# A change to a kernel

A Trainium2 kernel in Tile. Each change is traced through the code before it is run; then its result is given, and at the end why.

## The inputs

From the reference program:

~~~python
D_MODEL = 1024
BATCH = 1
SEQ = 256
DEPTH = 1
HEAD_DIM = 64
N_GROUPS = 4
GROUP_WIDTH = D_MODEL // N_GROUPS
H_FOX = GROUP_WIDTH // HEAD_DIM
H_DIFF = GROUP_WIDTH // HEAD_DIM
DIFF_QK_DIM = HEAD_DIM // 2
H_DSA = GROUP_WIDTH // HEAD_DIM
H_IDX = 4
D_IDX = 64
K_SEL_MAX = 256
CONV_CH = GROUP_WIDTH
CONV_WIDTH = 31
Q_BLOCK = 128
NUM_BUCKETS = 32
MAX_DISTANCE = 128
N_BIAS_HEADS = H_DIFF + H_DSA
N_EXPERTS = 32
TOP_K = 4
D_FF = D_MODEL
SWIGLU_LIMIT = 7.0
SWIGLU_ALPHA = 1.702
FORGET_BIAS_INIT = 4.0
DEEPNORM_ALPHA = (2 * DEPTH) ** 0.25
DEEPNORM_BETA = (8 * DEPTH) ** -0.25
LN_EPS = 1e-5
IN_WIDTHS = (GROUP_WIDTH, GROUP_WIDTH, GROUP_WIDTH, H_FOX,
             GROUP_WIDTH, GROUP_WIDTH, GROUP_WIDTH,
             GROUP_WIDTH, GROUP_WIDTH, GROUP_WIDTH, H_IDX * D_IDX, D_IDX, H_IDX,
             2 * CONV_CH)
N_IN = sum(IN_WIDTHS)
SPLIT_POINTS = tuple(sum(IN_WIDTHS[:i + 1]) for i in range(len(IN_WIDTHS) - 1))
V_SLOTS = (2, 6, 9)
F_SLOT = 3
~~~

The reference program's inputs, by name, type and shape:

~~~text
x: float32 [1, 256, 1024]
rel_bias: float32 [32, 8]
w_in: float32 [1, 1024, 3144]
forget_b: float32 [1, 4]
diff_lambda: float32 [1, 4, 32]
diff_norm_g: float32 [1, 64]
conv_w: float32 [1, 31, 256]
conv_b: float32 [1, 256]
conv_ln_g: float32 [1, 256]
conv_ln_b: float32 [1, 256]
w_out: float32 [1, 1024, 1024]
ln1_g: float32 [1, 1024]
ln1_b: float32 [1, 1024]
router_w: float32 [1, 1024, 32]
router_b: float32 [1, 32]
w_gu: float32 [1, 32, 1024, 2048]
b_gu: float32 [1, 32, 2048]
w_down: float32 [1, 32, 1024, 1024]
b_down: float32 [1, 32, 1024]
ln2_g: float32 [1, 1024]
ln2_b: float32 [1, 1024]
~~~

## The kernel

This version passes the check below. Parts that the changes do not touch are left out, as marked.

~~~python
import math
from contextlib import ExitStack
import numpy as np
import concourse.bass as bass
import concourse.tile as tile
from concourse import mybir
from concourse.bass import ds
import concourse._compat as _compat
def _warn_once_fixed(msg, *args, **kwargs):
    pass
_compat.warn_once_per_call_stack = _warn_once_fixed
_compat.log.warn_once_per_call_stack = _warn_once_fixed
try:
    bass.log.warn_once_per_call_stack = _warn_once_fixed
except Exception:
    pass
F32 = mybir.dt.float32
F32R = mybir.dt.float32r
I32 = mybir.dt.int32
AF = mybir.ActivationFunctionType
OP = mybir.AluOpType
AX = mybir.AxisListType
PSUM = bass.MemoryType.PSUM
PE, DVE, ACT, SP = (mybir.EngineType.PE, mybir.EngineType.DVE, mybir.EngineType.Activation,
                    mybir.EngineType.SP)
L, D, E, SLOTS = 256, 1024, 32, 32
ALPHA = 2 ** 0.25
EPS = 1e-5
LAMBDA_INIT = 0.8 - 0.6 * math.exp(0.0)
NEG = -1e30
BIG = 3e38
RING = 16
SLOT = 2048
KEEP = 6
CT = 16
WARM = 8
WARM3 = 8
WARM4 = 2
LARGE = 5
UPS = ((0, 2), (2, 4), (4, 8))
DOWNS = ((0, 1), (2, 3))
_W = (256, 256, 256, 4, 256, 256, 256, 256, 256, 256, 256, 64, 4, 512)
_N = ("fq", "fk", "fv", "ff", "dq", "dk", "dv", "sq", "sk", "sv", "iq", "ik", "iw", "cu")
_OFF = {n: (sum(_W[:i]), w) for i, (n, w) in enumerate(zip(_N, _W))}
CHUNKS = (("iq",), ("ik", "iw", "ff"), ("cu", 0), ("cu", 1), ("dq",), ("dk",), ("dv",), ("sq",), ("sk",), ("sv",),
          ("fq",), ("fk",), ("fv",))
def _cols(c):
    if len(c) == 2:
        o = _OFF[c[0]][0] + 256 * c[1]
        return [(o, 256)]
    return [_OFF[n] for n in c]
CW = [sum(w for _, w in _cols(c)) for c in CHUNKS]
NWI = len(CHUNKS)
_STAY = [("ident", 128), ("ones", 128), ("strict", 128), ("iota", 128), ("krow", 32), ("kcol", 2), ("sigma", 32),
         ("rep", 128), ("qmask", 4), ("half", 1), ("g1", 8), ("b1", 8)]
_FIRST = [("tri", 128), ("tri1", 128), ("causal", 256), ("hmask", 2), ("fb", 4), ("rb", 32), ("lam", 128), ("dng", 1),
          ("cw", 62), ("cb", 2), ("clg", 2), ("clb", 2), ("rw", 256)]
PK, PKW = {}, []
for _i, _l in enumerate((_STAY, _FIRST)):
    _o = 0
    for _n, _w in _l:
# ... lines 62 to 64 left out
SIGMA = [0, 13, 25, 17, 8, 19, 4, 18, 24, 6, 16, 7, 15, 3, 21, 11, 10, 1, 26, 22, 28, 5, 14, 20, 2, 23, 9, 27, 12, 29, 30, 31]
NPASS = [-(-min(L, 4 * L // max(1, _r)) // 32) for _r in SIGMA]
def _buckets():
    n = np.arange(L)
    nf = np.maximum(n, 1).astype(np.float32)
    large = 16 + (np.log(nf / np.float32(16)) / np.float32(math.log(128 / 16)) * np.float32(16)).astype(np.int32)
    return np.where(n < 16, n, np.minimum(large, 31))
def layout(x, rel_bias, w_in, forget_b, diff_lambda, diff_norm_g, conv_w, conv_b, conv_ln_g, conv_ln_b,
           w_out, ln1_g, ln1_b, router_w, router_b, w_gu, b_gu, w_down, b_down, ln2_g, ln2_b):
    f = np.float32
    A = {}
    A["xt"] = np.ascontiguousarray(x[0].T.reshape(8, 128, L).transpose(1, 0, 2))
    A["xs"] = np.ascontiguousarray(x[0].reshape(2, 128, D).transpose(1, 0, 2))
    for i, c in enumerate(CHUNKS):
        w = np.concatenate([w_in[0][:, o:o + n] for o, n in _cols(c)], axis=1)
        A[f"wi{i}"] = np.ascontiguousarray(w.reshape(8, 128, CW[i]).transpose(1, 0, 2)).reshape(128, 8 * CW[i])
# ... lines 81 to 91 left out
    P = {}
# ... lines 93 to 97 left out
    P["causal"] = np.where(k[None] <= i[:, None] + 128, 0.0, NEG).astype(f)
    P["ones"] = P["tri1"] = np.ones((128, 128), f)
    e = np.arange(E)
    key = np.where(e < 1, 1e5, -e)
# ... lines 102 to 108 left out
    P["fb"] = np.broadcast_to(forget_b, (128, 4))
    P["rb"] = np.broadcast_to(router_b, (128, 32))
    P["lam"] = np.broadcast_to(diff_lambda.reshape(1, 128), (128, 128))
    P["dng"] = np.tile(diff_norm_g[0], 2)[:, None]
    P["cw"] = conv_w[0].T.reshape(2, 128, 31).transpose(1, 0, 2).reshape(128, 62)
    for n, a in (("cb", conv_b), ("clg", conv_ln_g), ("clb", conv_ln_b)):
        P[n] = a[0].reshape(2, 128).T
    P["g1"] = ln1_g[0].reshape(8, 128).T
    P["b1"] = ln1_b[0].reshape(8, 128).T
    P["rw"] = router_w[0].reshape(8, 128, 32).transpose(1, 0, 2).reshape(128, 256)
    for n, l in (("pk0", _STAY), ("pk1", _FIRST)):
        A[n] = np.ascontiguousarray(np.concatenate([np.asarray(P[m], f) for m, _ in l], axis=1))
# ... lines 121 to 125 left out
def body(ctx, tc, nc, A, out, dbg=None):
    pk_p = ctx.enter_context(tc.tile_pool(name="pk", bufs=1))
    ring = ctx.enter_context(tc.tile_pool(name="ring", bufs=1))
    ps = ctx.enter_context(tc.tile_pool(name="ps", bufs=1, space=PSUM))
    ctx.enter_context(tc.manual_schedule())
    free_slots = list(range(RING))
    V, S, T, G = nc.vector, nc.scalar, nc.tensor, nc.gpsimd
    def dump(name, t):
        if dbg and name in dbg:
            nc.sync.dma_start(dbg[name], t)
    def bank(tag, shape, name=None):
        return ps.tile(shape, F32, name=name or tag, tag=tag)
    srcs = [(A[f"wi{i}"], 8 * CW[i]) for i in range(NWI)] + [(A["wo"][c], SLOT) for c in range(4)]
    srcs += [(A["we"][0, c], SLOT) for c in range(12)]
    tiles, fixed, where = [], {}, {}
    def slot(name="s", stay=False):
        i = free_slots.pop(0)
        t = fixed.get(i)
        if t is None:
            t = ring.tile([128, SLOT], F32, name=f"{name}{len(where)}", tag=f"w{i}")
            if stay:
                fixed[i] = t
        where[id(t)] = i, t
        return t
    def prefetch(keep, most=32):
        while len(free_slots) > keep and len(tiles) < min(len(srcs), most):
            src, w = srcs[len(tiles)]
            t = slot("w", len(tiles) >= NWI + 4)
            nc.sync.dma_start(t[:, :w], src)
            tiles.append(t)
    def free(*ts, keep=KEEP):
        free_slots.extend(where[id(t)][0] for t in ts)
        prefetch(keep)
    pk = [pk_p.tile([128, PKW[0]], F32, name="pk0")]
    def par(n, m=None):
        i, o, w = PK[n]
        return pk[i][:, o:o + (m or w)]
    ident = par("ident")
    bgs = [pk_p.tile([128, 512], F32, name=f"bg{i}") for i in range(2)]
    bd = pk_p.tile([128, 256], F32, name="bd")
    R1 = pk_p.tile([128, 2, 32], F32, name="R1")
    gates = pk_p.tile([128, 2, 32], F32, name="gates")
    fe = ExitStack()
    fp = fe.enter_context(tc.tile_pool(name="fe", bufs=1))
    fw = fe.enter_context(tc.tile_pool(name="few", bufs=2))
    xt = fp.tile([128, 8, L], F32, name="xt", tag="xt")
    xhl = [slot(), slot()]
    xh, xl = [t.rearrange("p (k n) -> p k n", k=8) for t in xhl]
    t5 = fp.tile([128, 8, L], F32, name="t5", tag="t5")
    tiles.append(slot("w"))
    for k in range(0, 8, 2):
        nc.sync.dma_start(xt[:, k:k + 2], A["xt"][:, k:k + 2])
        nc.sync.dma_start(tiles[0][:, k * 256:k * 256 + 512], A["wi0"][:, k * 256:k * 256 + 512])
    prefetch(KEEP, 3)
    pk.append(fp.tile([128, PKW[1]], F32, name="pk1"))
    for i in range(2):
        nc.sync.dma_start(pk[i], A[f"pk{i}"])
    prefetch(KEEP, 6)
    nc.sync.dma_start(t5, A["t5"])
    prefetch(KEEP)
    nc.scalar.dma_start(bd, A["bd"])
    def warm(tag, n, t=ident):
        p = bank(tag, [128, 128], "warm")
        for _ in range(n):
            T.matmul(p, t, t, start=True, stop=True)
    zero = fp.tile([128, 128], F32, name="zero", tag="sg")
    V.memset(zero, 0.0)
    warm("b7", WARM, zero)
    def rsqrt(t):
        G.tensor_tensor(t, t, par("half").to_broadcast(list(t.shape)), op=OP.pow)
    def R(t):
        return t.bitcast(F32R)
    def split(hi, lo, src):
        S.activation(R(hi), src, AF.Copy)
        V.tensor_tensor(R(lo), src, hi, op=OP.subtract)
    def mm3(o, l, r, first, last):
        for i, (x, y) in enumerate(((0, 0), (0, 1), (1, 0))):
            T.matmul(o, R(l[x]), R(r[y]), start=first and i == 0, stop=last and i == 2)
    for a in (0, 4):
        split(xh[:, a:a + 4], xl[:, a:a + 4], xt[:, a:a + 4])
    W, hi = {}, {}
    def view(t, c):
        return t[:, :8 * CW[c] if c < NWI else SLOT].rearrange("p (k n) -> p k n", k=8 if c < NWI else 2)
    def prep_hi(c):
        hi[c] = [slot("h")]
        S.activation(R(view(hi[c][0], c)), view(tiles[c], c), AF.Copy)
    def prep_lo(c, eng=V):
        hi[c].append(slot("l"))
        W[c] = [view(t, c) for t in hi[c]]
        eng.tensor_tensor(R(W[c][1]), view(tiles[c], c), W[c][0], op=OP.subtract)
        free(tiles[c], keep=KEEP)
    def prep(c, eng=V):
        prep_hi(c)
        prep_lo(c, eng)
    def done(c, keep=KEEP):
        free(*hi.get(c, [tiles[c]]), keep=keep)
    def projT(c, tag, rows=(128, 128)):
        p = bank(tag, [128, len(rows), L], "pj")
        for b, n in enumerate(rows):
            for k in range(8):
                o = slice(b * 128, b * 128 + n)
                if c in W:
                    mm3(p[:n, b], [w[:, k, o] for w in W[c]], (xh[:, k], xl[:, k]), k == 0, k == 7)
                else:
                    T.matmul(p[:n, b], view(tiles[c], c)[:, k, o], xt[:, k], start=k == 0, stop=k == 7)
        return p
    def projR(c, p, tbs=(0, 1)):
        for tb in tbs:
            s = slice(tb * 128, tb * 128 + 128)
            for k in range(8):
                mm3(p[:, tb], (xh[:, k, s], xl[:, k, s]), [w[:, k] for w in W[c]], k == 0, k == 7)
    def evac(name, p, scale=1.0, tag=None):
        t = fp.tile([128, 2, 256], F32, name=name, tag=tag or name)
        S.activation(t, p, AF.Copy, scale=scale)
        return t
    mx = fp.tile([128, 4, 2, 4], F32, name="mx")
    sm = fp.tile([128, 4, 2, 4], F32, name="sm")
    def soft(gi, qb, srcs_, biases):
        kl = 128 * (qb + 1)
        Pt = fw.tile([128, 4, L], F32, name="Pt", tag="Pt", bufs=3)
        m = mx[:, gi, qb]
        s = sm[:, gi, qb]
        for i in range(4):
            V.tensor_tensor_reduce(Pt[:, i, :kl], srcs_[i], biases[i], 1.0, -BIG, OP.add, OP.max, m[:, i:i + 1])
        V.tensor_scalar(m, m, -1.0, None, op0=OP.mult)
        for i in range(4):
            S.activation(Pt[:, i, :kl], Pt[:, i, :kl], AF.Exp, bias=m[:, i:i + 1], accum_out=s[:, i:i + 1])
        return Pt, s
    def soft64(gi, qb, pp, biasf):
        return soft(gi, qb, [pp(h) for h in range(4)], [biasf(h) for h in range(4)])
    def norm64(Ps, qb):
        kl = 128 * (qb + 1)
        Pt, s = Ps
        V.reciprocal(s, s)
        for h in range(4):
            V.tensor_scalar(Pt[:, h, :kl], Pt[:, h, :kl], s[:, h:h + 1], None, op0=OP.mult)
        return Pt
    def scores64(q, k, qb, tags, extra=None):
        kl = 128 * (qb + 1)
        p = [bank(t, [128, 2, kl], "sc") for t in tags]
        for h in range(4):
            r = slice(64 * (h % 2), 64 * (h % 2) + 64)
            T.matmul(p[h % 2][:, h // 2], q[r, h // 2, qb * 128:qb * 128 + 128], k[r, h // 2, :kl], start=True,
                     stop=extra is None)
            if extra is not None:
                extra(p[h % 2][:, h // 2], h, qb)
        return lambda h: p[h % 2][:, h // 2]
    def transp(P, qb, PT, tags):
        if qb == 0:
            p = bank(tags[0], [128, 4, 128], "tp")
            for h in range(4):
                T.transpose(p[:, h], P[:, h, :128], ident)
            S.activation(PT[:, :, 0], p, AF.Copy)
        else:
            for hp in range(2):
                p = bank(tags[hp], [128, 2, 2, 128], "tp")
                for a in range(2):
                    for kb in range(2):
                        T.transpose(p[:, a, kb], P[:, 2 * hp + a, kb * 128:kb * 128 + 128], ident)
                S.activation(PT[:, 2 * hp:2 * hp + 2, 1:3], p, AF.Copy)
    def pt_tile():
        t = slot()
        return t, t[:, :1536].rearrange("p (h b n) -> p h b n", h=4, b=3)
    def pv(PT, v, tag):
        py = bank(tag, [128, 2, L], "py")
        for h in range(4):
            r = slice(64 * (h % 2), 64 * (h % 2) + 64)
            T.matmul(py[r, h // 2], v[:, 0, 64 * h:64 * h + 64], PT[:, h, 0:2], start=True, stop=False)
            T.matmul(py[r, h // 2, 128:], v[:, 1, 64 * h:64 * h + 64], PT[:, h, 2], start=False, stop=True)
        return py
    w = view(tiles[0], 0)
    ps0 = [bank(f"b{b}", [128, L], "pj") for b in range(2)]
    for k in range(8):
        for b in range(2):
            T.matmul(ps0[b], w[:, k, b * 128:b * 128 + 128], xt[:, k], start=k == 0, stop=k == 7)
    done(0)
    prep(2)
    iq = fp.tile([128, 2, L], F32, name="iq", tag="q1")
    for b in range(2):
        S.activation(iq[:, b], ps0[b], AF.Copy)
    p = projT(1, "b7", (72,))
    done(1)
    ik = fp.tile([128, L], F32, name="ik")
    iwT = fp.tile([8, L], F32, name="iwT")
    S.activation(iwT, p[64:72, 0], AF.Copy)
    S.activation(ik[0:64], p[0:64, 0], AF.Copy)
    S.activation(ik[64:128], p[0:64, 0], AF.Copy)
    prep(3)
    pa = projT(2, "b6")
    done(2)
    p = bank("b0", [128, 2, 8], "iw")
    for tb in range(2):
        T.transpose(p[:, tb], iwT[:, tb * 128:tb * 128 + 128], ident[0:8, 0:8])
    p1 = [bank(f"b{2 + a}", [128, 2, L], "is") for a in range(2)]
    p0 = [bank(f"b{4 + a}", [128, 2, 128], "is") for a in range(2)]
    for qb in (1, 0):
        for h in range(4):
            r = slice(64 * (h % 2), 64 * (h % 2) + 64)
            T.matmul((p1 if qb else p0)[h % 2][:, h // 2], iq[r, h // 2, qb * 128:qb * 128 + 128],
                     ik[r, :128 * (qb + 1)], start=True, stop=True)
    prep(4, G)
    iw16 = fp.tile([128, 2, 4], F32, name="iw16")
    lf = fp.tile([128, 2, 4], F32, name="lf")
    V.tensor_scalar(iw16, p[:, :, 0:4], 1.0 / 16, None, op0=OP.mult)
    V.tensor_tensor(lf, p[:, :, 4:8], par("fb")[:, None, :].to_broadcast([128, 2, 4]), op=OP.add)
    rel = pk_p.tile([128, 2, 2, L], F32, name="rel", tag="z")
    rel0 = fp.tile([128, 2, 2, 128], F32, name="rel0", tag="q2")
    for a in range(2):
        S.activation(rel[:, a], p1[a], AF.Relu)
    for a in range(2):
        S.activation(rel0[:, a], p0[a], AF.Relu)
    isc = {}
    for qb, r in ((1, rel), (0, rel0)):
        kl = 128 * (qb + 1)
        sc = fp.tile([128, L], F32, name=f"isc{qb}")[:, :kl]
        mask = par("causal")[:, L - kl:]
        for h in range(4):
            V.scalar_tensor_tensor(sc, r[:, h % 2, h // 2], iw16[:, qb, h:h + 1], mask if h == 0 else sc,
                                   op0=OP.mult, op1=OP.add)
        isc[qb] = sc
    def topk(qb, r0, r1):
        sc = isc[qb]
        for r in range(r0, r1):
            m8 = fw.tile([128, 8], F32, name="m8", tag="m8")
            V.max(m8, sc)
            V.match_replace(sc, m8, sc, -BIG)
        if r1 == 8:
            V.tensor_scalar(sc, sc, -2e38, NEG, op0=OP.is_gt, op1=OP.mult)
    lt = fp.tile([128, 2, 32], F32, name="lt")
    lam4 = par("lam").rearrange("p (a b c) -> p a b c", a=2, b=2)
    V.tensor_tensor(lt, lam4[:, :, 0], lam4[:, :, 1], op=OP.mult)
    ls = fp.tile([128, 2], F32, name="ls")
    V.tensor_reduce(ls, lt, AX.X, OP.add)
    nlf = fp.tile([128, 2, 4], F32, name="nlf")
    V.tensor_scalar(nlf, lf, -1.0, None, op0=OP.mult)
    V.tensor_tensor(lf, lf, nlf, op=OP.min)
    S.activation(ls, ls, AF.Exp)
    S.activation(lf, lf, AF.Exp)
    S.activation(lf, lf, AF.Ln, bias=1.0)
    pg = projT(3, "b7")
    done(3)
    prep(5, G)
    cga = fp.tile([128, 2, 30 + L], F32, name="cga", tag="cga")
    G.memset(cga[:, :, :30], 0.0)
    sg = fp.tile([128, 2, L], F32, name="sg", tag="sg")
    S.activation(sg, pg, AF.Sigmoid)
    V.tensor_tensor(cga[:, :, 30:], pa, sg, op=OP.mult)
    cv = [fp.tile([128, 2, L], F32, name=f"cv{i}") for i in range(2)]
    cw = par("cw").rearrange("p (b j) -> p b j", b=2)
    prod = fp.tile([128, 2, L], F32, name="prod", tag="sg")
    def conv_pool(j0, j1):
        for j in range(j0, j1):
            o = prod if j else cv[0]
            G.tensor_tensor(o, cga[:, :, j:j + L], cw[:, :, j:j + 1].to_broadcast([128, 2, L]), op=OP.mult)
            if j:
                G.tensor_tensor(cv[0], cv[0], prod, op=OP.add)
    def conv_vec(j0, j1):
        for j in range(j0, j1):
            for b in range(2):
                x, w = cga[:, b, j:j + L], cw[:, b, j:j + 1]
                if j == CT:
                    V.tensor_scalar(cv[1][:, b], x, w, par("cb")[:, b:b + 1], op0=OP.mult, op1=OP.add)
                else:
                    V.scalar_tensor_tensor(cv[1][:, b], x, w, cv[1][:, b], op0=OP.mult, op1=OP.add)
    conv_pool(0, CT)
    prep(6)
    V.scalar_tensor_tensor(nlf, nlf, 0.0, lf, op0=OP.max, op1=OP.add)
    nlam = fp.tile([128, 1], F32, name="nlam")
    V.tensor_tensor(nlam, ls[:, 1:2], ls[:, 0:1], op=OP.subtract)
    V.tensor_scalar(nlam, nlam, -LAMBDA_INIT, None, op0=OP.add)
    dng = fp.tile([128, 1], F32, name="dng")
    V.tensor_scalar(dng, par("dng"), 1.0 - LAMBDA_INIT, None, op0=OP.mult)
    prep(7)
    p = projT(4, "b0")
    done(4)
    dq = evac("dq", p, 32 ** -0.5, "q2")
    prep(8)
    topk(1, 0, 4)
    p = projT(5, "b1")
    done(5)
    dk = evac("dk", p, tag="k2")
    def scores_diff(qb):
        kl = 128 * (qb + 1)
        p = [bank(f"b{2 + a}", [128, 2, kl], "ds") for a in range(4)]
        for hp in range(2):
            for a in range(4):
                r = slice(32 * a, 32 * a + 32)
                T.matmul(p[a][:, hp], dq[r, hp, qb * 128:qb * 128 + 128], dk[r, hp, :kl], start=True, stop=True)
        return p
    def soft_diff(ds_, qb, hp):
        kl = 128 * (qb + 1)
        return soft(1 + 2 * hp, qb, [ds_[a][:, hp] for a in range(4)],
                    [t5[:, 2 * hp + a // 2, L - kl:] for a in range(4)])
    Pdt = slot()
    Pd = [Pdt[:, 512 * qb:512 + 1024 * qb].rearrange("p (h n) -> p h n", h=4) for qb in range(2)]
    def norm_diff(Ps, qb, hp):
        kl = 128 * (qb + 1)
        Pt, s = Ps
        V.reciprocal(s, s)
        s2 = s.rearrange("p (h m) -> p h m", m=2)[:, :, 1]
        V.tensor_scalar(s2, s2, nlam, None, op0=OP.mult)
        for j in range(2):
            d = Pd[qb][:, 2 * hp + j]
            V.tensor_scalar(d, Pt[:, 2 * j, :kl], s[:, 2 * j:2 * j + 1], None, op0=OP.mult)
            V.scalar_tensor_tensor(d, Pt[:, 2 * j + 1, :kl], s[:, 2 * j + 1:2 * j + 2], d, op0=OP.mult, op1=OP.add)
    prep(9)
    ds_ = scores_diff(1)
    prep_hi(10)
    p = bank("b0", [128, 2, 256], "pr")
    projR(6, p)
    done(6)
    dv = evac("dv", p)
    d10 = soft_diff(ds_, 1, 0)
    d11 = soft_diff(ds_, 1, 1)
    topk(1, 4, 8)
    topk(0, 0, 8)
    dbias = [fp.tile([128, 4, 128], F32, name="dbias0"), t5[:, 4:8]]
    for qb in (0, 1):
        kl = 128 * (qb + 1)
        for h in range(4):
            G.tensor_tensor(dbias[qb][:, h], t5[:, 4 + h, L - kl:], isc[qb], op=OP.add)
    prep_lo(10)
    p = projT(7, "b1")
    done(7)
    sq = evac("sq", p, 0.125, "q1")
    norm_diff(d10, 1, 0)
    norm_diff(d11, 1, 1)
    prep_hi(11)
    p = projT(8, "b0")
    done(8)
    sk = evac("sk", p)
    ds_ = scores_diff(0)
    d00 = soft_diff(ds_, 0, 0)
    d01 = soft_diff(ds_, 0, 1)
    prep_lo(11)
    p = bank("b1", [128, 2, 256], "pr")
    projR(9, p)
    done(9)
    sv = evac("sv", p, tag="k2")
    prep_hi(12)
    norm_diff(d00, 0, 0)
    f1 = scores64(sq, sk, 1, ("b6", "b7"))
    norm_diff(d01, 0, 1)
    p = projT(10, "b0")
    done(10)
    fq = evac("fq", p, 0.125, "q2")
    f0 = scores64(sq, sk, 0, ("b2", "b3"))
    s1 = soft64(2, 1, f1, lambda h: dbias[1][:, h])
    prep_lo(12)
    s0 = soft64(2, 0, f0, lambda h: dbias[0][:, h])
    p = projT(11, "b1")
    done(11)
    fk = evac("fk", p)
    PTt, PT = pt_tile()
    transp(Pd[1], 1, PT, ("b4", "b5"))
    transp(Pd[0], 0, PT, ("b2",))
    P1 = norm64(s1, 1)
    P0 = norm64(s0, 0)
    prep_hi(13)
    prep_lo(13, G)
    conv_vec(CT, CT + 13)
    p = bank("b0", [128, 2, 256], "pr")
    projR(12, p, (0,))
    py = pv(PT, dv, "b5")
    free(Pdt, PTt)
    y2 = fp.tile([128, 2, L], F32, name="y2", tag="sg")
    S.activation(y2, py, AF.Square)
    projR(12, p, (1,))
    done(12)
    free(*xhl)
    pm = bank("b4", [128, 8], "ms")
    for i in range(4):
        T.matmul(pm[:, 2 * i:2 * i + 2], y2[:, i % 2, i // 2 * 128:i // 2 * 128 + 128], par("hmask"), start=True, stop=True)
    rms = fp.tile([128, 8], F32, name="rms")
    V.tensor_scalar(rms, pm, 1.0 / 64, EPS, op0=OP.mult, op1=OP.add)
    rsqrt(rms)
    fv = evac("fv", p, tag="dv")
    prep_hi(14)
    prep_lo(14, G)
    prep_hi(15)
    prep_lo(15, G)
    rwg = fp.tile([128, 2, 8, 32], F32, name="rwg")
    rw = par("rw").rearrange("p (k e) -> p k e", k=8)
    for i, n in enumerate(("g1", "b1")):
        G.tensor_tensor(rwg[:, i], rw, par(n)[:, :, None].to_broadcast([128, 8, 32]), op=OP.mult)
    rsum = fp.tile([128, 2, 32], F32, name="rsum")
    V.tensor_reduce(rsum, rwg.rearrange("p i k e -> p i e k"), AX.X, OP.add)
    p = bank("b6", [128, 2, 32], "pb")
    T.matmul(p, par("ones"), rsum, start=True, stop=True)
    rs = fp.tile([128, 2, 32], F32, name="rsx")
    V.tensor_copy(rs[:, 0], p[:, 0])
    V.tensor_tensor(rs[:, 1], p[:, 1], par("rb"), op=OP.add)
    tri = par("tri")
    triw = par("tri", L)
    def decay(o, h, qb):
        T.matmul(o, nlf[:, 0, h:h + 1].to_broadcast([128, 128]), triw[:, :128 * (qb + 1)], start=False, stop=qb == 0)
        if qb:
            T.matmul(o[:, 128:], nlf[:, 1, h:h + 1].to_broadcast([128, 128]), tri, start=False, stop=True)
    f1 = scores64(fq, fk, 1, ("b2", "b3"), decay)
    rx = fp.tile([128, 8, 64], F32, name="rx", tag="q1")
    S.activation(rx, rms[:, :, None].to_broadcast([128, 8, 64]), AF.Copy)
    PTt, PT = pt_tile()
    transp(P1, 1, PT, ("b6", "b7"))
    transp(P0, 0, PT, ("b1",))
    pm = bank("b0", [128, 2, L], "rs")
    for i in range(4):
        T.matmul(pm[:, i % 2, i // 2 * 128:i // 2 * 128 + 128], rx[:, 2 * i:2 * i + 2].rearrange("p a b -> p (a b)"), ident,
                 start=True, stop=True)
    f0 = scores64(fq, fk, 0, ("b4", "b6"), decay)
    pd = pv(PT, sv, "b7")
    free(PTt)
    S.activation(y2, pm, AF.Copy)
    s1 = soft64(0, 1, f1, lambda h: par("causal"))
    yhl = [slot(), slot()]
    yh, yl = [t.rearrange("p (k n) -> p k n", k=8) for t in yhl]
    V.scalar_tensor_tensor(y2, py, dng, y2, op0=OP.mult, op1=OP.mult)
    split(yh[:, 2:4], yl[:, 2:4], y2)
    s0 = soft64(0, 0, f0, lambda h: par("causal")[:, 128:])
    split(yh[:, 4:6], yl[:, 4:6], pd)
    xs = fp.tile([128, 2, D], F32, name="xs", tag="xt")
    nc.scalar.dma_start(xs, A["xs"])
    mix = [[bank(f"b{t}", [128, 512], "mix") for t in ts] for ts in ((0, 5), (1, 3))]
    def out_proj(c, k0, tbs=(0, 1)):
        w = W[NWI + c]
        for tb in tbs:
            for k in range(2):
                y = [t[:, k0 + k, tb * 128:tb * 128 + 128] for t in (yh, yl)]
                for n in range(2):
                    mm3(mix[tb][n], y, [t[:, k, n * 512:n * 512 + 512] for t in w], c == 0 and k == 0, c == 3 and k == 1)
        if 1 in tbs:
            done(NWI + c, 4)
    conv_vec(CT + 13, 31)
    V.tensor_tensor(cv[0], cv[0], cv[1], op=OP.add)
    F1 = norm64(s1, 1)
    F0 = norm64(s0, 0)
    prep_hi(16)
    out_proj(0, 2)
    rest = slot("res", True)
    res = rest.rearrange("p (j d) -> p j d", j=2)
    nc.sync.dma_start(rest, A["rows"][0:1].to_broadcast([128, SLOT]))
    cz = fp.tile([128, 2, 2, 128], F32, name="cz", tag="q2")
    pc = bank("b6", [128, 2, 2, 128], "pc")
    for tb in range(2):
        for b in range(2):
            T.transpose(pc[:, tb, b], cv[0][:, b, tb * 128:tb * 128 + 128], ident)
    st = fp.tile([128, 2, 6], F32, name="st", tag="st")
    mv = fp.tile([128, 2, 2], F32, name="mv", tag="mv")
    for tb in range(2):
        V.bn_stats(st[:, tb], pc[:, tb].rearrange("p a b -> p (a b)"))
    for tb in range(2):
        V.bn_aggr(mv[:, tb], st[:, tb])
    V.tensor_scalar(mv[:, :, 1:2], mv[:, :, 1:2], EPS, None, op0=OP.add)
    rsqrt(mv[:, :, 1])
    for tb in range(2):
        V.tensor_scalar(cz[:, tb], pc[:, tb], mv[:, tb, 0:1], mv[:, tb, 1:2], op0=OP.subtract, op1=OP.mult)
    prep_lo(16)
    PTt, PT = pt_tile()
    transp(F1, 1, PT, ("b2", "b7"))
    transp(F0, 0, PT, ("b2",))
    out_proj(1, 4, (0,))
    pz = bank("b6", [128, 2, 2, 128], "pz")
    for tb in range(2):
        for b in range(2):
            T.transpose(pz[:, b, tb], cz[:, tb, b], ident)
    cl = fp.tile([128, 2, L], F32, name="cl", tag="k2")
    cs = fp.tile([128, 2, L], F32, name="cs", tag="cga")
    for b in range(2):
        v = pz[:, b].rearrange("p a b -> p (a b)")
        g, c = par("clg")[:, b:b + 1], par("clb")[:, b:b + 1]
        S.activation(cs[:, b], v, AF.Sigmoid, bias=c, scale=g)
        V.tensor_scalar(cl[:, b], v, g, c, op0=OP.mult, op1=OP.add)
    V.tensor_tensor(cl, cl, cs, op=OP.mult)
    split(yh[:, 6:8], yl[:, 6:8], cl)
    bg = fp.tile([128, 512], F32, name="bg", tag="cga")
    nc.sync.dma_start(bg, A["bg"])
    out_proj(1, 4, (1,))
    py = pv(PT, fv, "b4")
    free(PTt)
    split(yh[:, 0:2], yl[:, 0:2], py)
    S.activation(rest, rest, AF.Copy, scale=ALPHA)
    split(*bgs, bg)
    out_proj(2, 6)
    out_proj(3, 0)
    free(*yhl, keep=0)
    def layernorm_stats(v):
        st = pk_p.tile([128, 2, 6], F32, name="lst", tag="lst")
        mv = pk_p.tile([128, 3], F32, name="lmv", tag="lmv", bufs=2)
        for n in range(2):
            V.bn_stats(st[:, n], v[:, n * 512:n * 512 + 512])
        V.bn_aggr(mv[:, 0:2], st)
        V.tensor_scalar(mv[:, 1:2], mv[:, 1:2], EPS, None, op0=OP.add)
        rsqrt(mv[:, 1:2])
        return mv
    z = pk_p.tile([128, 2, D], F32, name="z", tag="z")
    zT = fp.tile([128, 8, L], F32, name="zT", tag="t5")
    pl = [bank(t, [128, 32], "pl") for t in ("b4", "b6")]
    lg = pk_p.tile([128, 2, 36], F32, name="lg")
    lr = fp.tile([128, 2, 36], F32, name="lr")
    lb = fp.tile([128, 2, 32], F32, name="lb")
    m8 = pk_p.tile([128, 2, 8], F32, name="rm8")
    m4 = fp.tile([128, 2, 8], F32, name="rm4")
    sel = pk_p.tile([128, 2, 32], F32, name="sel")
    gs = pk_p.tile([128, 2], F32, name="gs")
    nm = pk_p.tile([128, 4], F32, name="nm")
    G.memset(lg[:, :, 32:], BIG)
    G.memset(m4[:, :, 4:], BIG)
    mvs = []
    def residual(tb):
        for n in range(2):
            o = z[:, tb, n * 512:n * 512 + 512]
            V.scalar_tensor_tensor(o, xs[:, tb, n * 512:n * 512 + 512], ALPHA, mix[tb][n], op0=OP.mult, op1=OP.add)
    def z_trans(tb):
        for g in range(2):
            p = bank(("b2", "b7")[g], [128, 4, 128], "zt")
            for a in range(4):
                k = 4 * g + a
                T.transpose(p[:, a], z[:, tb, k * 128:k * 128 + 128], ident)
            S.activation(zT[:, 4 * g:4 * g + 4, tb * 128:tb * 128 + 128], p, AF.Copy)
    def logits(tb):
        for k in range(8):
            T.matmul(pl[tb], zT[:, k, tb * 128:tb * 128 + 128], rwg[:, 0, k], start=k == 0, stop=k == 7)
    def normalize(tb):
        mv = mvs[tb]
        V.scalar_tensor_tensor(nm[:, tb:tb + 1], mv[:, 0:1], -1.0, mv[:, 1:2], op0=OP.mult, op1=OP.mult)
        V.scalar_tensor_tensor(lb[:, tb], rs[:, 0], nm[:, tb:tb + 1], rs[:, 1], op0=OP.mult, op1=OP.add)
        S.activation(z[:, tb], z[:, tb], AF.Identity, bias=nm[:, tb:tb + 1], scale=mv[:, 1:2])
    def choose(tb):
        V.scalar_tensor_tensor(lg[:, tb, :32], pl[tb], mvs[tb][:, 1:2], lb[:, tb], op0=OP.mult, op1=OP.add)
        V.max(m8[:, tb], lg[:, tb, :32])
        V.tensor_copy(m4[:, tb, :4], m8[:, tb, :4])
        V.match_replace(lr[:, tb], m4[:, tb], lg[:, tb], -BIG)
        V.tensor_scalar(sel[:, tb], lr[:, tb, :32], -2e38, None, op0=OP.is_lt)
    residual(0)
    z_trans(0)
    mvs.append(layernorm_stats(z[:, 0]))
    residual(1)
    z_trans(1)
    mvs.append(layernorm_stats(z[:, 1]))
    for tb in range(2):
        logits(tb)
    for tb in range(2):
        normalize(tb)
    warm("b0", WARM3)
    for tb in range(2):
        choose(tb)
    V.tensor_scalar(nm[:, 2:4], m8[:, :, 0], -1.0, None, op0=OP.mult)
    for tb in range(2):
        S.activation(gates[:, tb], lg[:, tb, :32], AF.Exp, bias=nm[:, 2 + tb:3 + tb])
    fe.close()
    mo = ctx.enter_context(tc.tile_pool(name="mo", bufs=1))
    mw = ctx.enter_context(tc.tile_pool(name="mw", bufs=2))
    iota = par("iota")
    acc = mo.tile([128, 2, D], F32, name="acc")
    fixed[RING] = mo.tile([128, SLOT], F32, name="wx")
    free_slots.append(RING)
    gT = mo.tile([128, L], F32, name="gT")
    hT8 = mo.tile([128, 8, 2, 128], F32, name="hT8")
    sel_q = mo.tile([128, 4, E], F32, name="sel_q")
    Rp = mo.tile([128, 2, E + 1], F32, name="Rp")
    gp = mo.tile([128, 2, E + 1], F32, name="gp")
    cnt = mo.tile([1, E], I32, name="cnt")
    cnt0 = mo.tile([1, 1], I32, name="cnt0")
    eid = mo.tile([1, E], I32, name="eid")
    kr = mo.tile([32, E], F32, name="kr")
    kc = mo.tile([32, 3], F32, name="kc")
    perm = mo.tile([32, E], F32, name="perm")
    for t in (Rp, gp):
        G.memset(t[:, :, E:], 0.0)
    R1T = hT8[0:32, 0].rearrange("p a b -> p (a b)")
    def order():
        pr_ = bank("b0", [32, E], "kr")
        pc_ = bank("b5", [32, 1], "kc")
        for tb in range(2):
            T.matmul(pr_, par("ones")[:, 0:32], sel[:, tb], start=tb == 0, stop=tb == 1)
        for tb in range(2):
            T.matmul(pc_, sel[:, tb], par("ones")[:, 0:1], start=tb == 0, stop=tb == 1)
        pr = [bank("b6", [128, 32], "pr0"), bank("b7", [128, 32], "pr1")]
        T.matmul(pr[0], par("strict"), sel[:, 0], start=True, stop=True)
        T.matmul(pr[1], par("ones"), sel[:, 0], start=True, stop=False)
        T.matmul(pr[1], par("strict"), sel[:, 1], start=False, stop=True)
        warm("b1", WARM4)
        V.tensor_copy(kc[:, 1:2], pc_)
        V.scalar_tensor_tensor(kr, pr_, 32.0, par("krow")[0:32], op0=OP.mult, op1=OP.add)
# ... lines 709 to 711 left out
        V.scalar_tensor_tensor(R1[:, 0], pr[0], 1.0, sel[:, 0], op0=OP.add, op1=OP.mult)
        V.tensor_reduce(kc[:, 2:3], perm, AX.X, OP.add)
        V.scalar_tensor_tensor(R1[:, 1], pr[1], 1.0, sel[:, 1], op0=OP.add, op1=OP.mult)
        V.tensor_scalar(perm, par("sigma")[0:32], kc[:, 2:3], None, op0=OP.is_equal)
        one_hot_x(0, 0)
        ps_ = [bank(tag, [1, E], "ord") for tag in ("b0", "b5")]
        for p, col in zip(ps_, (kc[:, 1:2], par("kcol")[0:32, 1:2])):
            T.matmul(p, col, perm, start=True, stop=True)
        for p, t in zip(ps_, (cnt, eid)):
            V.tensor_copy(t, p)
        po = {}
        def transposed(src, tT, tag):
            p = po[tag] = bank(tag, [128, L], "oT")
            for tb in range(2):
                T.transpose(p[0:32, tb * 128:tb * 128 + 128], src[:, tb], ident)
            S.activation(tT, p[0:32], AF.Copy)
        def permuted(tT, tag):
            p = po[tag][:, 0:2 * E].rearrange("p (t e) -> p t e", t=2)
            for tb in range(2):
                T.matmul(p[:, tb], tT[:, tb * 128:tb * 128 + 128], perm, start=True, stop=True)
            return p
        P = Px.rearrange("p t a b -> p t (a b)")
        pg = [bank(t, [128, 4, 128], "ga") for t in ("b6", "b7")]
        transposed(R1, R1T, "b2")
        gather_mm(P, pg[0], 0, 4)
        count(0)
        V.tensor_tensor(gates, gates, sel, op=OP.mult)
        V.tensor_reduce(gs, gates, AX.X, OP.add)
        V.reciprocal(gs, gs)
        V.tensor_tensor(gates, gates, gs[:, :, None].to_broadcast([128, 2, 32]), op=OP.mult)
        transposed(gates, gT[0:32], "b3")
        pq = bank("b1", [128, E], "sq")
        T.matmul(pq, par("rep")[0:32], perm, start=True, stop=True)
        pR = permuted(R1T, "b2")
        gather_ev(pg[0], XGx[0], 0, 4)
        gather_mm(P, pg[1], 4, 4)
        pG = permuted(gT[0:32], "b3")
        V.tensor_copy(Rp[:, :, :E], pR)
        V.tensor_tensor(sel_q, pq[:, None].to_broadcast([128, 4, E]),
                        par("qmask")[:, :, None].to_broadcast([128, 4, E]), op=OP.mult)
        gather_ev(pg[1], XGx[0], 4, 4)
        V.tensor_copy(gp[:, :, :E], pG)
    def gather_mm(P, p, k0, nk):
        for a in range(nk):
            k = k0 + a
            for tb in range(2):
                T.matmul(p[:, a], z[:, tb, k * 128:k * 128 + 128], P[:, tb], start=tb == 0, stop=tb == 1)
    def gather_ev(p, XG, k0, nk):
        for a in range(nk):
            k = k0 + a
            V.tensor_scalar(XG[:, k], p[:, a], par("g1")[:, k:k + 1], par("b1")[:, k:k + 1], op0=OP.mult, op1=OP.add)
    def gather(P, XG, k0, nk, tag):
        p = bank(tag, [128, nk, XG.shape[2]], "ga")
        gather_mm(P, p, k0, nk)
        gather_ev(p, XG, k0, nk)
    sels = {}
    def select(e):
        if e < E:
            sels[e] = mw.tile([128, 128], F32, name="sel_e", tag="sel_e")
            G.tensor_copy(R(sels[e]).rearrange("p (q s) -> p q s", q=4), sel_q[:, :, e:e + 1].to_broadcast([128, 4, SLOTS]))
    def bias(gu, e):
        for i, b in enumerate(bgs):
            T.matmul(gu, R(sels[e]), R(b), start=i == 0, stop=False, skip_group_check=True)
    def up(gu, wt, xg, ks):
        for k in ks:
            w = wt[k].rearrange("p (q n) -> p q n", q=4)
            for q in range(4):
                T.matmul(gu[32 * q:32 * q + 32], xg(k), w[:, q], start=False, stop=k == 7, skip_group_check=True)
    def act(gu, h):
        g, u = gu[:, 0:256], gu[:, 256:512]
        gc = mo.tile([128, 256], F32, name="gc", tag="gc")
        V.tensor_scalar(gc, g, 7.0, None, op0=OP.min)
        S.activation(h, gc, AF.Sigmoid, scale=1.702)
        V.tensor_scalar(u, u, 7.0, -7.0, op0=OP.min, op1=OP.max)
        V.scalar_tensor_tensor(gc, u, 1.0, gc, op0=OP.add, op1=OP.mult)
        V.tensor_tensor(h, h, gc, op=OP.mult)
    def h_trans(h, hT, gu):
        p = gu[:, 0:256].rearrange("p (a b) -> p a b", a=2)
        for j in range(2):
            T.transpose(p[:, j], h[:, j * 128:j * 128 + 128], ident)
        V.tensor_copy(hT, p)
    def down(wt, hT, rot, y, c):
        j = c // 2
        for q in (c % 2 * 2, c % 2 * 2 + 1):
            w = wt[8 + c].rearrange("p (c n) -> p c n", c=2)[:, q % 2]
            for n in range(4):
                o = 32 * ((n + rot) % 4)
                T.matmul(y[o:o + 32], hT[:, j, 32 * q:32 * q + 32], w[:, n * 256:n * 256 + 256],
                         start=(j == 0 and q == 0), stop=(j == 1 and q == 3), skip_group_check=True)
    NQ = E // 4
    XGs, PGs = {}, {}
    def start_quad(i):
        e0 = 4 * i + 1
        XGs[i] = mw.tile([128, 8, 4 * SLOTS], F32, name="XG", tag="XG")
        P = mo.tile([128, 2, 4, SLOTS], F32, name="P", tag="P")
        PG = mw.tile([128, 2, 2, 4, SLOTS], F32, name="PG", tag="PG")
        for tb in range(2):
            V.tensor_tensor(P[:, tb], iota[:, None, :SLOTS].to_broadcast([128, 4, SLOTS]),
                            Rp[:, tb, e0:e0 + 4, None].to_broadcast([128, 4, SLOTS]), op=OP.is_equal)
        for tb in range(2):
            for a in range(2):
                V.tensor_tensor(PG[:, tb, a], P[:, tb], gp[:, tb, e0:e0 + 4, None].to_broadcast([128, 4, SLOTS]),
                                op=OP.mult)
        PGs[i] = PG.rearrange("p t r a b -> p t (r a b)")
        return P.rearrange("p t a b -> p t (a b)")
    def pg_trans(PG, pgT, n0):
        p = bank("b6" if final else "b5", [128, 4, 128], "pgt")
        for a in range(2):
            s = 32 * ((4 - n0 - a) % 4)
            for tb in range(2):
                T.transpose(p[:, 2 * a + tb], PG[:, tb, s:s + 128], ident)
        S.activation(pgT[:, 2 * n0:2 * n0 + 4], p, AF.Copy)
    final = {}
    def carry(tb):
        for m in range(2):
            p = final[tb, m] = bank(("b2", "b5", "b3", "b4")[2 * tb + m], [128, 512], "final")
            T.matmul(p, ident, acc[:, tb, m * 512:m * 512 + 512], start=True, stop=False, skip_group_check=True)
    def scatter(pgT, ys, tb, m):
        f = final.get((tb, m))
        p = bank(f"b{1 + 2 * tb + m}", [128, 512], "sc") if f is None else f
        for n in range(2):
            T.matmul(p[:, n * 256:n * 256 + 256], pgT[:, 2 * (2 * m + n) + tb], ys[:, 2 * m + n],
                     start=f is None, stop=True, skip_group_check=True)
        if f is None:
            o = acc[:, tb, m * 512:m * 512 + 512]
            V.tensor_tensor(o, o, p, op=OP.add)
    def scatter_all(pgT, ys):
        for tb in range(2):
            for m in range(2):
                scatter(pgT, ys, tb, m)
    ys = mo.tile([128, 4, 256], F32, name="ys")
    G.memset(ys, 0.0)
    def b_down():
        p = bank("b3", [128, L], "gr")
        T.matmul(p, par("rep")[0:32], gT[0:32], start=True, stop=True)
        S.activation(gT, p, AF.Copy)
        for tb in range(2):
            for q in range(4):
                p = bank(f"b{1 + q}", [128, 256], "gb")
                g = slice(32 * q, 32 * q + 32)
                T.matmul(p, gT[g, tb * 128:tb * 128 + 128], bd[g], start=True, stop=True)
                a = acc[:, tb, q * 256:q * 256 + 256]
                V.tensor_tensor(a, a, p, op=OP.add)
    GU = tuple(f"b{p}" for p in range(8))
    XGx = [mo.tile([128, 8, 4 * SLOTS], F32, name=f"XGx{b}") for b in range(2)]
    hs = [mo.tile([128, 256], F32, name=f"h{p}") for p in range(2)]
    hTs = [hT8[:, p] for p in range(8)]
    Px = mo.tile([128, 2, 4, SLOTS], F32, name="Px")
    PGx = mo.tile([128, 2, 2, 4, SLOTS], F32, name="PGx")
# ... lines 861 to 865 left out
    def more(n, p):
        return tc.If(n > p * SLOTS, preferred_fallthrough_block=p == 0)
    def batch(e, p):
        return divmod(p - (e > 0), 4)
    def one_hot_x(e, p):
        rank = Rp[:, :, e] if e else R1[:, :, 0]
        for tb in range(2):
            V.tensor_scalar(Px[:, tb].rearrange("p a b -> p (a b)"), iota, float(p * SLOTS), rank[:, tb:tb + 1],
                            op0=OP.add, op1=OP.is_equal)
    def gather_batch(e, p):
        for k in (0, 4):
            gather(Px.rearrange("p t a b -> p t (a b)"), XGx[batch(e, p)[0]], k, 4, f"b{6 + k // 4}")
    def gather_x(e, n, np_, p):
        if p < np_:
            with more(n, p):
                one_hot_x(e, p)
                gather_batch(e, p)
                gather_x(e, n, np_, p + 4)
    def gather_early(e, n):
        if early(e + 1):
            m = count(e + 1)[1]
            with tc.If(n <= SLOTS):
                gather_x(e + 1, m, NPASS[e + 1], 1)
    def xg_of(e, p):
        if e and p == 0:
            i, j = divmod(e - 1, 4)
            return lambda k: XGs[i][:, k, SLOTS * j:SLOTS * j + SLOTS]
        i, j = batch(e, p)
        return lambda k: XGx[i][:, k, SLOTS * j:SLOTS * j + SLOTS]
    def large(e):
        return SIGMA[e] < LARGE
    def up_pass(e, wt, n, np_, gus, ks, p=0):
        if ks[0] == 0:
            bias(gus[p], e)
        up(gus[p], wt, xg_of(e, p), ks)
        if p + 1 < np_:
            with more(n, p + 1):
                up_pass(e, wt, n, np_, gus, ks, p + 1)
# ... lines 904 to 916 left out
    def rotation(e, p):
        return (e - 1) % 4 if e and p == 0 else batch(e, p)[1]
    def to_sbuf(e, y, p, dst):
        rot = rotation(e, p)
        for c in range(4):
            o = 32 * ((c + rot) % 4)
            V.tensor_copy(dst[o:o + 32, c], y[o:o + 32])
    def down_pass(e, wt, p):
        y = bank("b7" if e and p == 0 else GU[p], [128, 256], "y")
        for c in range(4):
            down(wt, hTs[p], rotation(e, p), y, c)
        to_sbuf(e, y, p, ys if e and p == 0 else ysx)
    DEFER = [e for e in range(E - 4) if large(e)]
    def one_hot_gates(e, p):
        one_hot_x(e, p)
        gate = gp[:, :, e] if e else gates[:, :, 0]
        for tb in range(2):
            V.tensor_scalar(PGx[:, tb], Px[:, tb, None].to_broadcast([128, 2, 4, SLOTS]), gate[:, tb:tb + 1], None,
                            op0=OP.mult)
    def down_batch(e, wt, n, np_, p):
        one_hot_gates(e, p)
        def passes(q):
            down_pass(e, wt, q)
            if q + 1 < min(np_, p + 4):
                with more(n, q + 1):
                    passes(q + 1)
        passes(p)
        scatter_batch()
        if p + 4 < np_:
            with more(n, p + 4):
                down_batch(e, wt, n, np_, p + 4)
    def scatter_batch():
        for n0 in (0, 2):
            pg_trans(PGx.rearrange("p t r a b -> p t (r a b)"), pgTx, n0)
        scatter_all(pgTx, ysx)
    def down_all(e, wt, n, np_, gus):
        def one():
            h_trans(hs[0], hTs[0], gus[0])
            down_pass(e, wt, 0)
        if np_ > 1:
            with more(n, 1) as c:
                down_pass(e, wt, 0)
                down_batch(e, wt, n, np_, 1)
            with c.Else():
                one()
        else:
            one()
    def down_part(e, wt, n, np_, yb, cs, p=0):
        for c in cs:
            down(wt, hTs[p], rotation(e, p), yb[p][:, 0:256], c)
        if p + 1 < np_:
            with more(n, p + 1):
                down_part(e, wt, n, np_, yb, cs, p + 1)
    def early(e):
        return e > 1 and SIGMA[e] < LARGE
    def evacuate(e, n, np_, yb, p=0):
        to_sbuf(e, yb[p][:, 0:256], p, ys if e and p == 0 else ybs[batch(e, p)[0]])
        if p + 1 < np_:
            with more(n, p + 1):
                evacuate(e, n, np_, yb, p + 1)
    def scatter_large(e, n, np_, p):
        one_hot_gates(e, p)
        for n0 in (0, 2):
            pg_trans(PGx.rearrange("p t r a b -> p t (r a b)"), pgTl, n0)
        scatter_all(pgTl, ybs[batch(e, p)[0]])
        if p + 4 < np_:
            with more(n, p + 4):
                scatter_large(e, n, np_, p + 4)
    loads = {0: (None, None, tiles[NWI + 4:])}
    def load(e, part):
        if e == 0 or e >= E:
            return
        if part == 0:
            loads[e] = (nc.values_load(cnt[:, e:e + 1], engines=(SP,)),
                        nc.values_load(eid[:, e:e + 1], engines=(SP,), min_val=0, max_val=E - 1), [])
        n, x, wt = loads[e]
        wt += [slot("w", True) for _ in range(4)]
        with more(n, 0):
            for c in range(4 * part, 4 * part + 4):
                nc.sync.dma_start(wt[c], A["we"][ds(x, 1), c].rearrange("o p n -> p (o n)"))
    counts = {}
    def count(e):
        if e not in counts:
            c = cnt[:, e:e + 1] if e else cnt0
            sets = [(PE,), (PE, DVE, ACT)] + [(DVE,)] * large(e) + [(PE, DVE, ACT, SP)] * (e == E - 2)
            counts[e] = [nc.values_load(c, engines=engines) for engines in sets]
        return counts[e]
    sels[0] = mw.tile([128, 128], F32, name="sel_e", tag="sel_e")
    G.tensor_tensor(R(sels[0]).rearrange("p (q s) -> p q s", q=4), par("qmask")[:, :, None].to_broadcast([128, 4, SLOTS]),
                    par("rep")[:, 0:1, None].to_broadcast([128, 4, SLOTS]), op=OP.mult)
    order()
    Pn = start_quad(0)
# ... lines 1009 to 1013 left out
    for e in range(E - 2):
# ... lines 1015 to 1026 left out
        if e == E - 3:
            g2 = mw.tile([128, D], F32, name="g2", tag="XG")
            b2 = hT8[:, 4:8].rearrange("p s j t -> p (s j t)")
            for t, c in ((g2, 0), (b2, D)):
                nc.sync.dma_start(t, A["rows"][1:2, c:c + D].to_broadcast([128, D]))
        if e and j == 0:
            if i + 1 < NQ:
                Pn = start_quad(i + 1)
            pgT = mo.tile([128, 8, 128], F32, name="pgT", tag="pgT")
# ... lines 1036 to 1058 left out
        elif i + 1 < NQ:
            gather(Pn, XGs[i + 1], 2 * j, 2, "b6")
        count(e + 1)
        if e - 1 in DEFER:
# ... lines 1063 to 1115 left out
    def finish(tb):
        mv = mvs[tb]
        f0, f1 = final[tb, 0], final[tb, 1]
        c1 = slice(512 + cut, D)
        S.activation(o[:, tb, c1], f1[:, cut:], AF.Identity, bias=mv[:, 2:3], scale=mv[:, 1:2])
        G.tensor_tensor(o[:, tb, c1], o[:, tb, c1], g2[:, c1], op=OP.mult)
        G.tensor_tensor(o[:, tb, c1], o[:, tb, c1], b2[:, c1], op=OP.add)
        for f, c in ((f0, slice(0, 512)), (f1[:, :cut], slice(512, 512 + cut))):
            V.scalar_tensor_tensor(o[:, tb, c], f, mv[:, 0:1], g2[:, c], op0=OP.subtract, op1=OP.mult)
        c0 = slice(0, 512 + cut)
        V.scalar_tensor_tensor(o[:, tb, c0], o[:, tb, c0], mv[:, 1:2], b2[:, c0], op0=OP.mult, op1=OP.add)
    for tb in range(2):
        st = pk_p.tile([128, 2, 6], F32, name="lst", tag="lst")
        mv = pk_p.tile([128, 3], F32, name="lmv", tag="lmv", bufs=2)
# ... lines 1130 to 1143 left out
_OUTS = [((1, L, D), "float32")]
def kernel(**inputs):
# ... lines 1146 to 1150 left out
    A = {}
    feed = {}
    for n, a in arrays.items():
        feed[f"in_{n}_dram"] = a
        A[n] = nc.dram_tensor(f"in_{n}_dram", a.shape, mybir.dt.from_np(a.dtype), kind="ExternalInput").ap()
    out = nc.dram_tensor("out_0_dram", _OUTS[0][0], F32, kind="ExternalOutput").ap()
# ... lines 1157 to 1162 left out
~~~

## The check

Each version is built for the chip and then run in the instruction-level simulator with its race detector on. The run must end, and the outputs must be finite and agree with the reference within bounds. A version can fail by a data race, a semaphore race, a deadlock, NaN or inf, wrong values, a read of memory that it has not written, or a refusal by the build. The simulator fills memory that was never written with NaN and refuses most reads of bytes that still belong to an earlier tile. Tile gives a tile its slot at its first write; tiles of one tag take their slots in the order in which the code first writes them, while other ready work may be reordered; a deadlock over slots is found when the kernel is built.

## Change 1, to the kernel above

~~~diff
--- before.py
+++ after.py
@@ -323,11 +323,17 @@
             r = slice(64 * (h % 2), 64 * (h % 2) + 64)
             T.matmul((p1 if qb else p0)[h % 2][:, h // 2], iq[r, h // 2, qb * 128:qb * 128 + 128],
                      ik[r, :128 * (qb + 1)], start=True, stop=True)
+    rwg = fp.tile([128, 2, 8, 32], F32, name="rwg")
+    rw = par("rw").rearrange("p (k e) -> p k e", k=8)
+    for i, n in enumerate(("g1", "b1")):
+        G.tensor_tensor(rwg[:, i], rw, par(n)[:, :, None].to_broadcast([128, 8, 32]), op=OP.mult)
     prep(4, G)
     iw16 = fp.tile([128, 2, 4], F32, name="iw16")
     lf = fp.tile([128, 2, 4], F32, name="lf")
     V.tensor_scalar(iw16, p[:, :, 0:4], 1.0 / 16, None, op0=OP.mult)
     V.tensor_tensor(lf, p[:, :, 4:8], par("fb")[:, None, :].to_broadcast([128, 2, 4]), op=OP.add)
+    rsum = fp.tile([128, 2, 32], F32, name="rsum")
+    V.tensor_reduce(rsum, rwg.rearrange("p i k e -> p i e k"), AX.X, OP.add)
     rel = pk_p.tile([128, 2, 2, L], F32, name="rel", tag="z")
     rel0 = fp.tile([128, 2, 2, 128], F32, name="rel0", tag="q2")
     for a in range(2):
@@ -504,17 +510,11 @@
     prep_lo(14, G)
     prep_hi(15)
     prep_lo(15, G)
-    rwg = fp.tile([128, 2, 8, 32], F32, name="rwg")
-    rw = par("rw").rearrange("p (k e) -> p k e", k=8)
-    for i, n in enumerate(("g1", "b1")):
-        G.tensor_tensor(rwg[:, i], rw, par(n)[:, :, None].to_broadcast([128, 8, 32]), op=OP.mult)
-    rsum = fp.tile([128, 2, 32], F32, name="rsum")
-    V.tensor_reduce(rsum, rwg.rearrange("p i k e -> p i e k"), AX.X, OP.add)
-    p = bank("b6", [128, 2, 32], "pb")
-    T.matmul(p, par("ones"), rsum, start=True, stop=True)
+    pb = bank("b6", [128, 2, 32], "pb")
+    T.matmul(pb, par("ones"), rsum, start=True, stop=True)
     rs = fp.tile([128, 2, 32], F32, name="rsx")
-    V.tensor_copy(rs[:, 0], p[:, 0])
-    V.tensor_tensor(rs[:, 1], p[:, 1], par("rb"), op=OP.add)
+    V.tensor_copy(rs[:, 0], pb[:, 0])
+    V.tensor_tensor(rs[:, 1], pb[:, 1], par("rb"), op=OP.add)
     tri = par("tri")
     triw = par("tri", L)
     def decay(o, h, qb):
~~~

### Trace

1. Hunks in order.
- Hunk 1a, before `prep(4, G)`: allocates `rwg` (fp, [128,2,8,32] F32, 2048 bytes per partition, default tag), the view `rw`, and two `G.tensor_tensor` multiplies reading `rw`, `g1`, `b1`.
- Hunk 1b, after the `lf` add: allocates `rsum` ([128,2,32], 256 bytes) and adds one `V.tensor_reduce` of `rwg`.
- Hunk 2, after `prep_lo(15, G)`: removes those lines and renames the b6 tile from `p` to `pb` in the matmul, the copy and the add.

2. Who writes the sources before the earlier reads? `rw` is in `_FIRST`, so `par("rw")` is `pk[1]`; `g1` and `b1` are in `_STAY`, so `pk[0]`. Both tiles are in the list before `nc.sync.dma_start(pk[i], A[f"pk{i}"])`, well above the new site. Tile tracks that RAW and gives the Pool reads a wait on the DMA. Nothing printed writes pk0 or pk1 again, so the values equal those read at the old site.

3. Could that DMA be stuck behind something the new Pool work must release? Before it, the sync queue carries the xt and wi0 pieces and `prefetch(KEEP, 3)`. Of the 16 ring slots, xhl takes 0 and 1, tile 0 takes 2, and prefetch takes 3 and 4. All are first uses of fresh slots, so no release is needed. The pk loads therefore finish without any compute; there is no cycle.

4. Pool order under `manual_schedule`. No printed Pool instruction in this stretch comes before the multiplies. After them comes the subtract of `prep(4, G)`, whose inputs are `tiles[4]` and the high part from ScalarE. The multiplies need only pk0 and pk1, so they delay the subtract but cannot block it. Each Q7 core reads its own partitions, and no operand moves across partitions; the operands are SBUF, legal for GpSimd.

5. Vector order. The reduce follows the `lf` add and waits for both Pool multiplies, which wait only on loads. Behind it come the `isc` instructions and later V work. No Pool multiply waits for V. The reduce reads i=0 and i=1 fully: view p i e k, axis X, 8 values of k into [128,2,32]. Shape and stride match the removed line, and F32 sums stay F32.

6. Does the insertion disturb a name? At the site `p` is `bank("b0", [128, 2, 8], "iw")`; the inserted loop binds `i` and `n`, not `p`. `iw16` reads `p[:, :, 0:4]` and `lf` reads `p[:, :, 4:8]`, still the transposed iw. `r`, `h`, `qb` are rebound by their own loops below. `projT`, `warm` and `view` use their own parameters or locals, and the next `for i in range(4)` rebinds `i`.

7. Are the `rwg` and `rsum` bytes safe across the much longer span? Both have default tags, hence "rwg" and "rsum". The shared fp tags printed are xt, t5, sg, q1, q2, k2, dv and cga; none matches. No lines are left out between the new site and `fe.close()`. `logits` reads `rwg[:, 0, k]` before that close, so the slot is still its own.

8. Space: the same two tags, same sizes and pool with bufs=1 over the same pool lifetime. Growth is zero bytes.

9. What does the rename leave behind? Earlier, `p = bank("b0", [128, 2, 256], "pr")` fed `fv = evac("fv", p, tag="dv")`. Now `p` keeps naming that b0 tile after the pb site. Is there a later read meant for b6? The following lines use f1, pm, pd, mix, pc and pz; `gather`, `scatter`, `z_trans` and the others bind their own p. The only readers of the b6 result are `V.tensor_copy(rs[:, 0], pb[:, 0])` and the add with `rb`, both renamed. A release follows a tile's accessors, and b0's last one is the fv evacuation, so `pm = bank("b0", ...)` waits for that alone.

10. PSUM: pb is first written at the same point of b6's order, after `f1 = scores64(sq, sk, 1, ("b6", "b7"))` and before the F-group transposes. The matmul has start=True and stop=True, 64 columns, so it overwrites. Its operand `rsum` was finished long before; Tile still orders V to PE.

11. Removed waits: the old site held Pool multiplies after `prep_lo(15, G)` and a V reduce. Ring slots are guarded by Tile's own accessor tracking, not by those instructions. `rsqrt(rms)` and the `prep_lo(14, G)` subtract keep their own dependencies.

12. Weighing: no fault follows from the printed lines. The omitted parts of kernel, layout and order are not touched. The riskiest new access is the early Pool read of `par("rw")`, closed by the tracked pk1 load issued earlier, `nc.sync.dma_start(pk[i], A[f"pk{i}"])`. The forecast is a pass with unchanged values.

Verdict before the run: it passes the check (chance of passing: 96 in 100).

### Result

The version passed the check.

## Why change 1 passed

A near version deadlocked:

~~~text
DeadlockException: Deadlock detected!
Tile pb_251 (needed by I-252, InstMatmult from kernel.py::338) is waiting for a slot of tag 'b6' of pool 'ps' (bufs=1); all of that tag's slots are held by pj_172.
If the tiles on a line above must be live at the same time, raise bufs= for their tag or give some of them another tag.
  line 1157, in kernel: with _tile.TileContext(nc) as tc:
~~~

From that version to this one:

~~~diff
--- before.py
+++ after.py
@@ -335,9 +335,4 @@
     rsum = fp.tile([128, 2, 32], F32, name="rsum")
     V.tensor_reduce(rsum, rwg.rearrange("p i k e -> p i e k"), AX.X, OP.add)
-    pb = bank("b6", [128, 2, 32], "pb")
-    T.matmul(pb, par("ones"), rsum, start=True, stop=True)
-    rs = fp.tile([128, 2, 32], F32, name="rsx")
-    V.tensor_copy(rs[:, 0], pb[:, 0])
-    V.tensor_tensor(rs[:, 1], pb[:, 1], par("rb"), op=OP.add)
     rel = pk_p.tile([128, 2, 2, L], F32, name="rel", tag="z")
     rel0 = fp.tile([128, 2, 2, 128], F32, name="rel0", tag="q2")
@@ -516,4 +511,9 @@
     prep_hi(15)
     prep_lo(15, G)
+    pb = bank("b6", [128, 2, 32], "pb")
+    T.matmul(pb, par("ones"), rsum, start=True, stop=True)
+    rs = fp.tile([128, 2, 32], F32, name="rsx")
+    V.tensor_copy(rs[:, 0], pb[:, 0])
+    V.tensor_tensor(rs[:, 1], pb[:, 1], par("rb"), op=OP.add)
     tri = par("tri")
     triw = par("tri", L)
~~~

The easiest place to break was bank b6. `pa = projT(2, "b6")` stays live until `V.tensor_tensor(cga[:, :, 30:], pa, sg, op=OP.mult)`, and `sg` needs `pg = projT(3, "b7")`.

The near version put `pb = bank("b6", [128, 2, 32], "pb")` and its matmul ahead of the matmuls of `pg = projT(3, "b7")`. Its message says pb_251, needed by I-252, waits for tag 'b6' held by pj_172. That holder is likely `pa`; only the tile names are printed. With `tc.manual_schedule()`, which likely keeps the written order, the PE would stop at the `pb` matmul, so `pg`, `sg` and the last read of `pa` never come. The vector reads of `pb` also stood ahead of that multiply. The deciding rule, in the message, is that the one slot of tag 'b6' must be released first.

This version moves early only `rwg` and `rsum`, which are SBUF tiles and take no bank. Their sources come from `nc.sync.dma_start(pk[i], A[f"pk{i}"])`, issued before. `pb` stays after `prep_lo(15, G)`. There the previous b6 user is `f1 = scores64(sq, sk, 1, ("b6", "b7"))`, whose readers in `s1 = soft64(2, 1, f1, ...)` are already issued. The reads of `pb` come before `transp(P1, 1, PT, ("b6", "b7"))`. The pass settles the simulated run; a chip run is not run.

The trace in hindsight. The forecast was right. Steps 2 to 5 decided the moved work: loaded sources, and Pool and vector waits that lead only to loads. Step 10 bears on the bank but is thin, and one part is false: it places `pb` in "b6's order" "before the F-group transposes". Those use `("b2", "b7")` and `("b2",)`; the next b6 user is `transp(P1, 1, PT, ("b6", "b7"))`. It also does not show that the readers of `f1` precede `pb`, nor that `pa` still holds b6 at the early site. Step 12 names the Pool read of `par("rw")` as riskiest; the near run points to the bank instead. Step 3's slots 0 to 4 recount correctly. The pass settles the doubts about space, names and lifetime in the simulator.

To carry over. When a precomputation is hoisted in a manually scheduled kernel, check separately whether its PSUM tile moves too, and whether the last reader of that bank's earlier tile depends on instructions placed behind the new matmul.
